# A change to a kernel

A Trainium2 kernel in Tile for eight cores. Each change is traced through the code before it is run; then its result is given, and at the end why.

## The inputs

From the reference program:

~~~python
D_MODEL = 1024
BATCH = 1
SEQ = 1024
DEPTH = 1
CHUNK = 64
N_META = 16
SWA_HEADS = 8
SWA_KV_HEADS = 2
SWA_HEAD_DIM = 64
SWA_WINDOW = 128
SWA_WIN_CHUNKS = SWA_WINDOW // CHUNK
MLA_HEADS = 4
MLA_NOPE = 128
MLA_ROPE = 64
MLA_V = 128
MLA_Q_LORA = 256
MLA_KV_LORA = 128
MLA_Q_BLOCK = 128
ROPE_BASE = 10000.0
REL_BUCKETS = 32
REL_MAX_DIST = 128
D_FF = 2816
EPS = 1e-6
NEG_INF = -1e30
SWA_Q_W = SWA_HEADS * SWA_HEAD_DIM
SWA_KV_W = SWA_KV_HEADS * SWA_HEAD_DIM
D_IN = SWA_Q_W + 2 * SWA_KV_W + MLA_Q_LORA + MLA_KV_LORA + MLA_ROPE
D_MIX_OUT = SWA_Q_W + MLA_HEADS * MLA_V
kernel_name = "hymba_swa_sink_mla_macaron"
_drawn_inputs = setup_float32
def setup_float32(seed: int = 0) -> dict:
    key = jax.random.key(0)
    ks = jax.random.split(key, 22)
    def nrm(k, shape, scale):
        return jax.random.normal(k, shape, jnp.float32) * scale
    def gain(k, shape):
        return 1.0 + 0.1 * jax.random.normal(k, shape, jnp.float32)
    return {
        "x": nrm(ks[0], (BATCH, SEQ, D_MODEL), 1.0),
        "meta_tokens": nrm(ks[1], (N_META, D_MODEL), 1.0),
        "g_ffn1": gain(ks[2], (DEPTH, D_MODEL)),
        "w1_gate": nrm(ks[3], (DEPTH, D_MODEL, D_FF), D_MODEL ** -0.5),
        "w1_up": nrm(ks[4], (DEPTH, D_MODEL, D_FF), D_MODEL ** -0.5),
        "w1_down": nrm(ks[5], (DEPTH, D_FF, D_MODEL), D_FF ** -0.5),
        "g_mix": gain(ks[6], (DEPTH, D_MODEL)),
        "w_in": nrm(ks[7], (DEPTH, D_MODEL, D_IN), D_MODEL ** -0.5),
        "sinks": nrm(ks[8], (DEPTH, SWA_HEADS), 1.0),
        "rel_bias": nrm(ks[9], (REL_BUCKETS, SWA_HEADS), 0.5),
        "g_q_lora": gain(ks[10], (DEPTH, MLA_Q_LORA)),
        "w_uq": nrm(ks[11], (DEPTH, MLA_Q_LORA, MLA_HEADS, MLA_NOPE + MLA_ROPE), MLA_Q_LORA ** -0.5),
        "g_kv_lora": gain(ks[12], (DEPTH, MLA_KV_LORA)),
        "w_uk": nrm(ks[13], (DEPTH, MLA_KV_LORA, MLA_HEADS, MLA_NOPE), MLA_KV_LORA ** -0.5),
        "w_uv": nrm(ks[14], (DEPTH, MLA_KV_LORA, MLA_HEADS, MLA_V), MLA_KV_LORA ** -0.5),
        "w_o": nrm(ks[15], (DEPTH, D_MIX_OUT, D_MODEL), D_MIX_OUT ** -0.5),
        "g_ffn2": gain(ks[16], (DEPTH, D_MODEL)),
        "w2_gate": nrm(ks[17], (DEPTH, D_MODEL, D_FF), D_MODEL ** -0.5),
        "w2_up": nrm(ks[18], (DEPTH, D_MODEL, D_FF), D_MODEL ** -0.5),
        "w2_down": nrm(ks[19], (DEPTH, D_FF, D_MODEL), D_FF ** -0.5),
        "g_final": gain(ks[20], (D_MODEL,)),
    }
def setup_float32(seed=0):
    import zlib
    import numpy as np
    out = dict(_drawn_inputs(seed))
    spreads = {}
    factors = {'sinks': 41.743, 'g_q_lora': 6.547, 'g_kv_lora': 4.594, 'rel_bias': 4.46, 'g_ffn2': 4.307}
    for name, (base, spread) in spreads.items():
        noise = np.random.default_rng([zlib.crc32(name.encode()), seed]).standard_normal(out[name].shape)
        drawn = base * np.exp(spread * noise) if base else spread * noise
        out[name] = __import__('jax').numpy.asarray(drawn.astype(out[name].dtype))
    for name, factor in factors.items():
        out[name] = (out[name] * factor).astype(out[name].dtype)
    return out
def setup_inputs():
    return {k: jnp.asarray(v).astype(jnp.bfloat16) for k, v in setup_float32(0).items()}
~~~

## The kernel

This version passes the check below. Parts that the changes do not touch are left out, as marked.

~~~python
import math
import ml_dtypes
import numpy as np
import concourse.bass as bass
import concourse.tile as tile
from concourse import mybir
from concourse.libnrt import PhysicalAddress, get_dma_mask_from_physical, logical_to_physical_core_id
BF = mybir.dt.bfloat16
F32 = mybir.dt.float32
F16 = mybir.dt.float16
ALU = mybir.AluOpType
ACTF = mybir.ActivationFunctionType
# ... lines 13 to 17 left out
NK = 1040
NB = 208
UW = 464
BIG = 60000.0
def input_shard_spec():
    return {
        "x": (None, PAIR, None),
        "meta_tokens": (PAIR, None),
        "w1_gate": (None, None, "hbm"),
        "w1_up": (None, None, "hbm"),
        "w1_down": (None, "hbm", None),
        "w2_gate": (None, None, "hbm"),
        "w2_up": (None, None, "hbm"),
# ... lines 31 to 36 left out
def _tables():
    inv = (np.float32(10000.0) ** (-np.arange(0, 64, 2, dtype=np.float32) / np.float32(64))).astype(np.float32)
    cs = np.zeros((8, 128, 130), np.float32)
    onehot = np.zeros((8, 32, UW), np.float32)
    bmask = np.zeros((8, 128, NB), np.float32)
    kmask = np.zeros((8, 2, NK), np.float32)
    for c in range(8):
# ... lines 44 to 46 left out
        cs[c] = np.concatenate([cos, cos, -sin, sin], axis=0)
# ... lines 48 to 61 left out
    return cs, onehot, bmask, kmask
def kernel(tc: tile.TileContext, ins: dict, outs: list) -> None:
    nc = tc.nc
    out = outs[0]
    cs_np, oh_np, bm_np, km_np = _tables()
    d_cs = nc.inline_tensor(cs_np, name="t_cs")
    d_oh = nc.inline_tensor(oh_np.astype(NPBF), name="t_oh")
    d_bm = nc.inline_tensor(bm_np.astype(NPBF), name="t_bm")
    d_km = nc.inline_tensor(km_np.astype(np.float16), name="t_km")
    d_id = nc.inline_tensor(np.eye(128).astype(NPBF), name="t_id")
    d_rev = nc.inline_tensor(np.eye(128)[::-1].copy().astype(NPBF), name="t_rev")
    ind = np.zeros((2, 512), np.float32)
    ind[0] = (np.arange(512) % 128 < 64)
# ... lines 75 to 80 stand in the diff
    with (
        tc.sbuf_pool(name="sb", bufs=1) as sb,
        tc.sbuf_pool(name="wk", bufs=2) as wk,
    ):
        def T(name, shape, dt=BF, tag=None):
            return sb.tile(shape, dt, name=name, tag=tag or name)
        ld = nc.sync.dma_start
        x2, mt = ins["x"][0], ins["meta_tokens"]
        xA, xB = T("xA", [128, 1024]), T("xB", [128, 1024])
        ident = T("ident", [128, 128])
        xm = T("xm", [4, 1024])
        g1b = T("g1b", [128, 8])
        tc.keep_in_program_order(nc.scalar.preload_act_table_set("natural_log_exp_and_others"))
# ... lines 94 to 106 stand in the diff
            for i in chunks:
                j0, w = GCH[i]
                for src, nm in ((wgate, "g"), (wup, "u")):
                    t = sb.tile([128, 8, w * 128], BF, name=f"w{n}{nm}{i}", tag=f"w{nm}{i}")
                    pat = "(p k) f -> p k f" if n == 1 else "(k p) f -> p k f"
                    ds.append(ld(t[:], src[0].rearrange(pat, k=8)[:, :, j0 * 128 : (j0 + w) * 128]))
                    ts[nm, i] = t
            return ts, ds
        def load_d(n, wdown):
            d, ds = [], []
            for i, (j0, w) in enumerate(DCH):
                t = sb.tile([128, w, 1024], BF, name=f"w{n}d{i}", tag=f"wd{i}")
                ds.append(ld(t[:], wdown[0, j0 * 128 : (j0 + w) * 128, :].rearrange("(j p) d -> p j d", p=128)))
                d.append(t)
            return d, ds
        def gpick(ts, nm, j):
            for i, (j0, w) in enumerate(GCH):
                if j0 <= j < j0 + w:
                    return ts[nm, i][:, :, (j - j0) * 128 : (j - j0 + 1) * 128]
        def dpick(ts, j):
            for t, (j0, w) in zip(ts, DCH):
                if j0 <= j < j0 + w:
                    return t[:, j - j0, :]
        relb, oh, bm = T("relb", [32, 8]), T("oh", [32, UW]), T("bm", [128, NB])
        gpid = nc.gpsimd.partition_id()
        def per_core(eng, t, d, p):
            eng.dma_start(t, d[:, :, :][bass.ds(p, 1)].rearrange("o p f -> (o p) f"))
# ... lines 134 to 141 stand in the diff
        xmo = T("xmo", [2, 1024])
        ld(xmo[:], mt[bass.ds(half * 2, 2), :])
        w1d, _ = load_d(1, ins["w1_down"])
        cs = T("cs", [128, 130], F32)
        per_core(nc.sync, cs[:], d_cs, pid)
        krx = T("krx", [66, NK], F16)
        per_core(nc.sync, krx[64:66], d_km, pid)
        qx = T("qx", [66, 512], F16)
        ld(qx[64:66], d_ind[:, :])
        fold = T("fold", [128, 128], F16)
        ld(fold[:], d_fold[:, :])
        rev = T("rev", [128, 128])
        ld(rev[:], d_rev[:, :])
        gb = T("gb", [128, 19])
        with nc.allow_non_contiguous_dma("small gains"):
            ld(gb[:, 0:8], ins["g_mix"][0].rearrange("(m p) -> p m", p=128))
            ld(gb[:, 8:16], ins["g_ffn2"][0].rearrange("(m p) -> p m", p=128))
            ld(gb[:, 16:18], ins["g_q_lora"][0].rearrange("(m p) -> p m", p=128))
            ld(gb[:, 18:19], ins["g_kv_lora"][0].rearrange("(m p) -> p m", p=128))
        win = T("win", [128, 8, 1216])
# ... lines 162 to 184 stand in the diff
        n2r = n2[:, 1]
        r2 = T("r2", [128, 1024])
        GROUP = [list(range(8))]
        def pair_send(cc, dst, src, sem):
            for arm in tc.SwitchCoreId([mybir.EngineType.Pool], n=128):
                me = arm.pa.phys
                pa = PhysicalAddress.from_phys(me ^ 1)
                cc.remote_dma(
                    dst, src, remote_sem=sem, pid=pa.pnc, routing_id=pa.rid,
                    dma_engine_mask=get_dma_mask_from_physical(me, me ^ 1),
# ... lines 195 to 204 stand in the diff
                return pool.tile(shape, dt, name=name, tag=tag, **kw)
            def rstd(r, ss, n):
                nc.scalar.activation(r, ss, ACTF.Ln, bias=epst[0 : ss.shape[0]], scale=1.0 / n)
# ... lines 208 to 271 stand in the diff
                    nc.tensor.matmul(pd[:], dpick(w1d, j)[:, m * 128 : (m + 1) * 128], hT[:, j, 130:260], start=j == 0, stop=j == 10)
                if m % 2:
                    nc.scalar.activation(s1[:, m, :], pd[:], ACTF.Copy, scale=0.5)
# ... lines 275 to 280 stand in the diff
            xmT = T("xmT", [128, 8, 2], F32)
            nc.vector.tensor_copy(xmT[:], pt[:])
# ... lines 283 to 370 stand in the diff
            psA_cm.__exit__(None, None, None)
        psS_cm = tc.psum_pool(name="psS", bufs=4, reuse_waits="tile")
        psS = psS_cm.__enter__()
        def t_tile(name, shape, dt=F32):
            return bank(psS, name, shape, dt, tag="t")
        def sc_tile(name, shape=[128, 2, 512]):
            return bank(psS, name, shape, F32, tag="sc", bufs=2)
        qa = T("qa", [128, 8, 128])
        nc.gpsimd.memset(qa[:], 0.0)
        rs8 = T("rs8", [128, 128], F32)
        nc.gpsimd.tensor_scalar(rs8[:], rs1[:, 0:128], 0.125, None, ALU.mult)
        vx, cm = T("vx", [128, 128]), T("cm", [128, 128], F16)
# ... lines 383 to 386 left out
        cqg, cqs = T("cqg", [128, 2, 128], F16), T("cqs", [128, 2, 128])
        qn, qt, ql = T("qn", [128, 4, 128], F16), T("qt", [128, 4, 128], F16), T("ql", [128, 4, 128], F16)
        rq, csq2 = T("rq", [128, 128], F32), T("csq2", [128, 128], F32)
        ckvR = ckvT[:].rearrange("p (r f) -> p r f", r=8)
        krR = krx[:].rearrange("p (r f) -> p r f", r=8)
        scale = 192.0 ** -0.5
        mixq, mix = T("mixq", [128, 1024]), T("mix", [128, 8, 128], tag="xmo")
        mx8, nm8, sm8, es8, ri8 = (T(n, [128, 8], F32) for n in ("mx8", "nm8", "sm8", "es8", "ri8"))
        psw = [T("psw%d" % a, [128, 4, 256], tag=("s1", "xown")[a]) for a in range(2)]
        for a in range(2):
            nc.gpsimd.memset(psw[a][:, :, NB:256], 0.0)
        ckv = T("ckv", [128, 9, 128], F16)
        pTs = [T("pTs%d" % a, [128, 4, 2, 128], tag=("sq1", "wkr")[a]) for a in range(2)]
        nmx, nms, sm, ri, mm = (T(n, [128, 4], F32) for n in ("nmx", "nms", "sm", "ri", "mm"))
        msb = T("msb", [128, 4, 16], F32)
        pm, pTm, ols = {}, {}, {}
        def proj2(name, c0, parts):
            p = t_tile(name, [128, 128])
            for i, n in enumerate(parts):
                for k in range(8):
                    nc.tensor.matmul(p[:], win[:, k, c0 : c0 + 128], n[:, k, 0:128], start=i + k == 0, stop=k == 7 and i == len(parts) - 1)
# ... lines 408 to 414 stand in the diff
        def swa_q(t):
            p = proj2("pqa", t * 128, (n1T,))
            nc.vector.tensor_tensor(qa[0:64, t, :], p[0:64], rs8[0:64], ALU.mult)
            nc.vector.tensor_tensor(qa[64:128, t + 4, :], p[64:128], rs8[64:128], ALU.mult)
        def q_norm():
            pqs = t_tile("pqs", [128, 128])
            for t in range(2):
                nc.tensor.matmul(pqs[:], ones[:], cqs[:, t, :], start=t == 0, stop=t == 1)
            rstd(rq[:], pqs[:], 256)
            nc.gpsimd.tensor_tensor(csq2[:], cs[:, 0:128], rq[:], ALU.mult)
        def q_nope():
            pn = t_tile("pn", [128, 4, 128])
            for h in range(4):
                for t in range(2):
                    nc.tensor.matmul(pn[:, h, :], wuq[:, t, h, 0:128], cqg[:, t, :], start=t == 0, stop=t == 1)
            nc.scalar.copy(qn[:], pn[:])
        def q_rope():
# ... lines 432 to 435 left out
            nc.vector.tensor_tensor(qt[:], pr[:], csq2[:].unsqueeze(1).to_broadcast([128, 4, 128]), ALU.mult)
        def q_latent():
            pl = t_tile("pl", [128, 4, 128])
            for h in range(4):
                nc.tensor.matmul(pl[:, h, :], wukT[:, h, :], qn[:, h, :], start=True, stop=True)
            nc.vector.tensor_tensor(ql[:], pl[:], rq[:].unsqueeze(1).to_broadcast([128, 4, 128]), ALU.mult)
        def q_fold():
            pqf = t_tile("pqf", [128, 512])
            nc.tensor.matmul(pqf[:], fold[:], qt[:].rearrange("p h q -> p (h q)"), start=True, stop=True)
            nc.scalar.copy(qx[0:64], pqf[0:64])
        def gathered():
            prev = (vpid + 7) % 8
            pv = kvall[:, bass.ds(prev, 1), :]
            nc.vector.tensor_copy(kband[:, 128:192], pv[:, 0, 0:64])
            nc.vector.tensor_copy(kband[:, 192:208].rearrange("p (r f) -> p r f", f=2), kvall[:, :, 64:66])
            nc.vector.tensor_copy(vx[:, 0:64], pv[:, 0, 66:130])
            nc.vector.tensor_copy(vx[:, 64:80].rearrange("p (r f) -> p r f", f=2), kvall[:, :, 130:132])
            nc.vector.tensor_copy(cm[:, 0:16].rearrange("p (r f) -> p r f", f=2), ckvR[:, :, 128:130])
        swt = {}
        def swa_scores(a):
            sc = sc_tile("sw").rearrange("p a (b c) -> p (a b) c", b=2)
            swt[a] = sc
            for i in range(4):
                nc.tensor.matmul(sc[:, i, 0:NB], rev[:], bias[:, 4 * a + i, :], start=True, stop=False)
                nc.tensor.matmul(sc[:, i, 0:NB], qa[:, 4 * a + i, :], kband[:], start=False, stop=True)
        def swa_exp(a):
            sc, c = swt[a], slice(4 * a, 4 * a + 4)
            nc.vector.tensor_reduce(mx8[:, c], sc[:, :, 0:NB], AX.X, ALU.max)
            nc.vector.tensor_tensor(mx8[:, c], mx8[:, c], snk[:, c], ALU.max)
            nc.vector.tensor_scalar(nm8[:, c], mx8[:, c], -1.0, None, ALU.mult)
            nc.gpsimd.tensor_tensor(es8[:, c], snk[:, c], nm8[:, c], ALU.add)
            for i in range(4):
                h = 4 * a + i
                nc.scalar.activation(psw[a][:, i, 0:NB], sc[:, i, 0:NB], ACTF.Exp, bias=nm8[:, h : h + 1])
            nc.scalar.activation(es8[:, c], es8[:, c], ACTF.Exp)
        def swa_turn(a):
            pt = t_tile("pts", [128, 4, 2, 128], BF)
            for i in range(4):
                for b in range(2):
                    nc.tensor.transpose(pt[:, i, b, :], psw[a][:, i, b * 128 : (b + 1) * 128], ident[:])
            nc.scalar.copy(pTs[a][:], pt[:])
        def swa_values(a):
# ... lines 478 to 482 left out
            nc.vector.tensor_tensor(sm8[:, c], pos[:, :, 64], es8[:, c], ALU.add)
            nc.vector.reciprocal(ri8[:, c], sm8[:, c])
            nc.vector.tensor_tensor(mixq[:, a * 256 : (a + 1) * 256].rearrange("p (h d) -> p h d", h=4), pos[:, :, 0:64],
                                    ri8[:, c].unsqueeze(2).to_broadcast([128, 4, 64]), ALU.mult)
        def swa_mix():
            pt = t_tile("ptmx", [128, 4, 128], BF)
            for k in range(4):
                nc.tensor.transpose(pt[:, k, :], mixq[:, k * 128 : (k + 1) * 128], ident[:])
            nc.vector.tensor_copy(mix[:, 0:4, :], pt[:])
        def turn_v():
            pt = t_tile("ptv", [128, 2, 128], BF)
            nc.tensor.transpose(pt[:, 0, :], vband[:, 0:128], ident[:])
            nc.tensor.transpose(pt[:, 1, :], vx[:], ident[:])
            nc.scalar.copy(vT[:, :, :, 0:64], pt[:].rearrange("p b (a d) -> p b a d", a=2))
        def turn_ckv():
            pt = t_tile("ptc", [128, 8, 128], F16)
            for i in range(8):
                nc.tensor.transpose(pt[:, i, :], ckvR[:, i, 0:128], identh[:])
            nc.vector.tensor_copy(ckv[:, 0:8, :], pt[:])
            pt = t_tile("ptc9", [128, 128], F16)
            nc.tensor.transpose(pt[:], cm[:], identh[:])
            nc.vector.tensor_copy(ckv[:, 8, :], pt[:])
        def mla_meta():
            pt = t_tile("ptms", [128, 4, 16])
            for h in range(4):
                o = pt[:, h, :].rearrange("p (r f) -> p r f", f=2)
                nc.tensor.matmul(o, ql[:, h, :], ckvR[:, :, 128:130], start=True, stop=False)
                nc.tensor.matmul(o, qx[:, h * 128 : (h + 1) * 128], krR[:, :, 128:130], start=False, stop=True)
            nc.vector.tensor_copy(msb[:], pt[:])
            nc.vector.tensor_reduce(mm[:], msb[:], AX.X, ALU.max)
        def mla_scores(h):
            sc = sc_tile("sc")
            hs = slice(h, h + 1)
# ... lines 516 to 519 left out
            nc.vector.tensor_reduce(nmx[:, hs], sc[:], AX.XY, ALU.max)
            nc.vector.tensor_scalar(nms[:, hs], nmx[:, hs], mm[:, hs], -scale, ALU.max, ALU.mult)
            p = T("p%d" % (h % 2), [128, 1152], F16)
            pm[h] = p
            nc.gpsimd.memset(p[:, NK:1152], 0.0)
            nc.scalar.activation(p[:, 1024:NK], msb[:, h, :], ACTF.Exp, bias=nms[:, hs], scale=scale)
            nc.scalar.activation(p[:, 0:1024].rearrange("p (a b) -> p a b", a=2), sc[:], ACTF.Exp, bias=nms[:, hs], scale=scale, accum_out=sm[:, hs])
        def mla_turn(h):
            p, hs = pm[h], slice(h, h + 1)
            pT = wk.tile([128, 9, 128], F16, name="pT", tag="pT")
            pTm[h] = pT
            pt = t_tile("ptp", [128, 8, 128], F16)
            for i in range(8):
                nc.tensor.transpose(pt[:, i, :], p[:, i * 128 : (i + 1) * 128], identh[:])
            p9 = t_tile("p9", [128, 128], F16)
            nc.tensor.transpose(p9[:], p[:, 1024:1152], identh[:])
            nc.vector.tensor_copy(pT[:, 0:8, :], pt[:])
            nc.vector.tensor_copy(pT[:, 8, :], p9[:])
            s2m = wk.tile([128, 1], F32, name="s2m", tag="s2m")
            nc.vector.tensor_reduce(s2m[:], p[:, 1024:NK], AX.X, ALU.add)
            nc.vector.tensor_tensor(sm[:, hs], sm[:, hs], s2m[:], ALU.add)
            nc.vector.reciprocal(ri[:, hs], sm[:, hs])
        def mla_values(h):
# ... lines 543 to 545 left out
            ols[h] = wk.tile([128, 128], BF, name="ol", tag="ol")
            nc.scalar.copy(ols[h][:], po[:])
        def mla_up(h):
            pu = t_tile("puv", [128, 128])
            nc.tensor.matmul(pu[:], ols[h][:], wuv[:, h, :], start=True, stop=True)
            nc.scalar.activation(mixq[:, 512 + h * 128 : 640 + h * 128], pu[:], ACTF.Copy, scale=ri[:, h : h + 1])
        def mla_mix(h):
            pt = t_tile("ptm2", [128, 128], BF)
            nc.tensor.transpose(pt[:], mixq[:, 512 + h * 128 : 640 + h * 128], ident[:])
            nc.vector.tensor_copy(mix[:, 4 + h, :], pt[:])
        pwo = []
        def wo_add(k, c):
            nc.tensor.matmul(pwo[c][:], mix[:, k, :], wo[:, k, c * 512 : (c + 1) * 512], start=k == 0, stop=k == 7)
        def residual(c):
# ... lines 560 to 566 stand in the diff
            swa_q(0)
            swa_q(1)
            q_norm()
            q_nope()
            swa_q(2)
            swa_q(3)
            q_rope()
            q_latent()
# ... lines 575 to 579 left out
        with tc.collective(replica_groups=GROUP, shared_outs=[n2r, r2[:], yall[:]], sems=9) as cc:
            s_n2, s_r2, *s_y = cc.sems
            with tc.manual_schedule(engines=ORDERED):
# ... lines 583 to 600 left out
                pwo.append(sc_tile("pwo0", [128, 512]))
# ... lines 602 to 612 left out
                pwo.append(sc_tile("pwo1", [128, 512]))
# ... lines 614 to 628 left out
            h2b = T("h2b", [128, 1024], tag="xB")
            nc.vector.tensor_copy(h2b[:, 0:512], pwo[0][:])
            nc.scalar.copy(h2b[:, 512:1024], pwo[1][:])
            ss2, r3 = T("ss2", [128, 2], F32), T("r3", [128, 1], F32)
            for c in range(2):
                j2 = wk.tile([128, 512], BF, name="j2", tag="jA")
                nc.scalar.activation(j2[:], h2b[:, c * 512 : (c + 1) * 512], ACTF.Square, accum_out=ss2[:, c : c + 1])
            n2u = T("n2u", [128, 8, 128], tag="n1T")
            for c in range(2):
                pt = t_tile("ptn", [128, 4, 128], BF)
                for m in range(4):
                    nc.tensor.transpose(pt[:, m, :], h2b[:, (4 * c + m) * 128 : (4 * c + m + 1) * 128], ident[:])
                nc.vector.tensor_tensor(n2u[:, 4 * c : 4 * c + 4, :], pt[:], gf2[:, 4 * c : 4 * c + 4].unsqueeze(2).to_broadcast([128, 4, 128]), ALU.mult)
            nc.vector.tensor_tensor(r3[:], ss2[:, 0:1], ss2[:, 1:2], ALU.add)
            rstd(r3[:], r3[:], 1024)
            tc.keep_in_program_order(nc.scalar.preload_act_table(ACTF.Silu))
            dg3 = T("dg3", [128, 128], F16)
            nc.vector.tensor_scalar(dg3[:], ident[:], r3[:], None, ALU.mult)
            pr3 = t_tile("pr3", [128, 128])
            nc.tensor.matmul(pr3[:], ones[:], dg3[:], start=True, stop=True)
            rs3 = T("rs3", [128, 128], F32)
            nc.vector.tensor_copy(rs3[:], pr3[:])
            for c in range(2):
                nc.vector.tensor_tensor(n2[:, 0, 4 * c : 4 * c + 4, :], n2u[:, 4 * c : 4 * c + 4, :],
                                        rs3[:].unsqueeze(1).to_broadcast([128, 4, 128]), ALU.mult)
            psS_cm.__exit__(None, None, None)
            psB_cm = tc.psum_pool(name="psB", bufs=8, reuse_waits="tile")
            psB = psB_cm.__enter__()
            pair_send(cc, n2r, n2[:, 0], s_n2)
            w2d, _ = load_d(2, ins["w2_down"])
            gfin = T("gfin", [128, 1024])
            gf_ap = ins["g_final"][:]
            ld(gfin[:], bass.AP(gf_ap.tensor, gf_ap.offset, [[0, 128], [1, 1024]]))
            h2h = T("h2h", [128, 11, 256], tag="hT")
            def gu2(j, who):
                n = 256 if who is None else 128
                pg, pu = bank(psB, "pg2", [128, n]), bank(psB, "pu2b", [128, n])
                g, u = gpick(w2, "g", j), gpick(w2, "u", j)
                for w, p in ((g, pg), (u, pu)):
# ... lines 668 to 670 left out
                sg = wk.tile([128, 256], F32, name="sg2", tag="sg")
                if who == 0:
                    gs = wk.tile([128, 2, 128], F32, name="gs", tag="gs")
# ... lines 674 to 679 left out
                c0 = 0 if who is None else who * 128
# ... lines 681 to 699 left out
            hg = T("hg", [128, 1024], F32)
# ... lines 701 to 716 left out
            for arm in tc.SwitchCoreId([mybir.EngineType.Pool], n=256):
                node, rank = arm.node_id_4, arm.logical % 8
                phys = [logical_to_physical_core_id(arm.logical - rank + r, node, trn_type="TRN2") for r in range(8)]
                if rank == 0:
                    for r in range(1, 8):
                        inc = bin(get_dma_mask_from_physical(phys[r], phys[0])).count("1")
                        cc.wait_inc(s_y[r - 1], inc, acquire=[yall[:, r, :]])
                else:
                    pa = PhysicalAddress.from_phys(phys[0], node_id=node)
                    cc.remote_dma(
                        yall[:, rank, :], y[:], remote_sem=s_y[rank - 1], pid=pa.pnc, routing_id=pa.rid,
# ... lines 728 to 734 left out
~~~

## The check

Each version is built for the chip and then run in the instruction-level simulator with its race detector on. The run must end, and the outputs must be finite and agree with the reference within bounds. A version can fail by a data race, a semaphore race, a deadlock, NaN or inf, wrong values, a read of memory that it has not written, or a refusal by the build. The simulator fills memory that was never written with NaN and refuses most reads of bytes that still belong to an earlier tile. Tile gives a tile its slot at its first write; tiles of one tag take their slots in the order in which the code first writes them, while other ready work may be reordered; a deadlock over slots is found when the kernel is built.

## Change 1, to the kernel above

~~~diff
--- before.py
+++ after.py
@@ -75,6 +75,7 @@
     ind[1] = 1 - ind[0]
     d_fold = nc.inline_tensor(np.tile(np.eye(64), (2, 2)).astype(np.float16), name="t_fold")
     d_ind = nc.inline_tensor((BIG * ind).astype(np.float16), name="t_ind")
+    ORDERED = {mybir.EngineType.PE, mybir.EngineType.DVE, mybir.EngineType.Activation}
     sync_dep = mybir.DependencyInfo(mybir.DependencyClass.Sync, mybir.DependencyReason.DATA)
     def after(dma, gate):
         tc.add_manual_dep(dma.ins, gate.ins.name, sync_dep, reason="load order")
@@ -94,13 +95,13 @@
         ld(xA[:], x2[0:128, :])
         ld(ident[:], d_id[:, :])
         ld(xB[:], x2[128:256, :])
-        ld(xm[:], mt[:, :])
-        ld(g1b[:], ins["g_ffn1"][0].rearrange("(p k) -> p k", k=8))
+        nc.gpsimd.dma_start(g1b[:], ins["g_ffn1"][0].rearrange("(p k) -> p k", k=8))
+        nc.gpsimd.dma_start(xm[:], mt[:, :])
         vpid = nc.vector.partition_id()
         vhalf = vpid % 2
         pid = nc.sync.partition_id()
         half = pid % 2
-        GCH = [(0, 2), (2, 3), (5, 3), (8, 3)]
+        GCH = [(0, 1), (1, 1), (2, 3), (5, 3), (8, 3)]
         DCH = [(0, 3), (3, 4), (7, 4)]
         def load_gu(n, wgate, wup, chunks):
             ts, ds = {}, []
@@ -134,8 +135,8 @@
         nc.gpsimd.dma_start(relb[:], ins["rel_bias"][:, :])
         per_core(nc.gpsimd, oh[:], d_oh, gpid)
         per_core(nc.gpsimd, bm[:], d_bm, gpid)
-        w1, _ = load_gu(1, ins["w1_gate"], ins["w1_up"], range(2))
-        w1x, _ = load_gu(1, ins["w1_gate"], ins["w1_up"], [2, 3])
+        w1, _ = load_gu(1, ins["w1_gate"], ins["w1_up"], range(3))
+        w1x, _ = load_gu(1, ins["w1_gate"], ins["w1_up"], [3, 4])
         w1.update(w1x)
         xown = T("xown", [128, 1024])
         ld(xown[:], x2[bass.ds(half * 128, 128), :])
@@ -162,23 +163,18 @@
         win_src = ins["w_in"][0].rearrange("(k p) n -> p k n", p=128)
         ld(win[:, :, 512:1216], win_src[:, :, 512:1216])
         wuq = T("wuq", [128, 2, 4, 192])
-        ld(wuq[:], ins["w_uq"][0].rearrange("(k p) h e -> p k h e", p=128))
         wuk = T("wuk", [128, 4, 128])
-        ld(wuk[:], ins["w_uk"][0])
         snk = T("snk", [128, 8])
-        sk_ap = ins["sinks"][:, :]
-        ld(snk[:], bass.AP(sk_ap.tensor, sk_ap.offset, [[0, 128], [1, 8]]))
         epst = T("epst", [128, 1], F32)
         nc.vector.memset(epst[:], EPS)
         g1 = T("g1", [128, 8], F32)
-        nc.gpsimd.tensor_copy(g1[:], g1b[:])
         identh = T("identh", [128, 128], F16)
-        nc.vector.tensor_copy(identh[:], ident[:])
+        nc.gpsimd.tensor_copy(identh[:], ident[:])
         ident2, ones = T("ident2", [128, 128]), T("ones", [128, 128])
         nc.gpsimd.memset(ones[:], 1.0)
         gf = T("gf", [128, 19], F32)
         gmix, gf2, gq, gkv = gf[:, 0:8], gf[:, 8:16], gf[:, 16:18], gf[:, 18:19]
-        r1, s1 = T("r1", [128, 8, 130]), T("s1", [128, 8, 130])
+        r1 = T("r1", [128, 8, 130])
         ckvT = T("ckvT", [128, NK], F16)
         kvall = T("kvall", [128, 8, 132])
         n2 = T("n2", [128, 2, 8, 128])
@@ -195,10 +191,10 @@
                 )
             cc.wait_inc(sem, 16, acquire=[dst])
         with tc.collective(
-            replica_groups=GROUP, shared_outs=[r1[:], ckvT[:], krx[0:64], kvall[:]], sems=2,
+            replica_groups=GROUP, shared_outs=[r1[:], ckvT[:], krx[0:64], kvall[:]], sems=4,
         ) as cc:
-            s_r1, s_kv = cc.sems
-            psA_cm = tc.psum_pool(name="psA", bufs=8, reuse_waits="tile")
+            s_r1, s_kv, s_kr, s_ck = cc.sems
+            psA_cm = tc.psum_pool(name="psA", bufs=7, reuse_waits="tile")
             psA = psA_cm.__enter__()
             def bank(pool, name, shape, dt=F32, tag="b", bufs=None):
                 kw = {} if bufs is None else {"bufs": bufs}
@@ -208,64 +204,104 @@
                 nc.scalar.activation(r, r, ACTF.Exp, scale=-0.5)
             warm = T("warm", [128, 512], tag="sq1")
             nc.vector.memset(warm[:], 0.0)
-            pwm = bank(psA, "pwm", [128, 512])
-            for _ in range(17):
+            pwm = bank(psA, "pwm", [128, 512], tag="x", bufs=1)
+            for _ in range(6):
                 nc.tensor.matmul(pwm[:], warm[:, 0:128], warm[:], start=True, stop=True)
+            xT = T("xT", [128, 8, 260], tag="hg")
+            xnT = T("xnT", [128, 8, 260], F16)
+            rsx = T("rsx", [128, 260], F32, tag="qn")
             jA, jV = wk.tile([128, 512], BF, name="jA", tag="jA"), wk.tile([128, 512], BF, name="jV", tag="jV")
             ssx, rx = T("ssx", [128, 2, 3], F32), T("rx", [128, 3], F32)
-            nc.vector.memset(ssx[:], 1.0)
-            for i, (src, n) in enumerate(((xA, 128), (xB, 128), (xm, 4))):
+            dgA, dgB, dgm = T("dgA", [128, 128], F16), T("dgB", [128, 128], F16), T("dgm", [4, 4], F16)
+            onesh = T("onesh", [128, 128], F16)
+            nc.gpsimd.memset(onesh[:], 1.0)
+            split = lambda t: t.rearrange("p k (h c) -> p k h c", h=2)
+            row = lambda t: t.rearrange("p (h c) -> p h c", h=2)
+            def squares(i, src, n):
                 nc.scalar.activation(jA[0:n], src[:, 0:512], ACTF.Square, accum_out=ssx[0:n, 0, i : i + 1])
                 nc.vector.scalar_tensor_tensor(jV[0:n], src[:, 512:1024], 1.0, src[:, 512:1024], ALU.mult, ALU.mult, accum_out=ssx[0:n, 1, i : i + 1])
-            nc.vector.tensor_tensor(rx[:], ssx[:, 0, :], ssx[:, 1, :], ALU.add)
-            rstd(rx[:], rx[:], 1024)
-            dgA, dgB, dgm = T("dgA", [128, 128], F16), T("dgB", [128, 128], F16), T("dgm", [4, 4], F16)
-            nc.vector.tensor_scalar(dgA[:], ident[:], rx[:, 0:1], None, ALU.mult)
-            nc.vector.tensor_scalar(dgB[:], ident[:], rx[:, 1:2], None, ALU.mult)
-            nc.vector.tensor_scalar(dgm[:], ident[0:4, 0:4], rx[0:4, 2:3], None, ALU.mult)
+            with tc.manual_schedule(engines=ORDERED):
+                nc.vector.memset(ssx[:], 1.0)
+                squares(0, xA, 128)
+                nc.vector.tensor_copy(g1[:], g1b[:])
+                ptx = [bank(psA, "ptx", [128, 2, 2, 128], BF) for _ in range(4)]
+                for h, src in ((0, xA), (1, xB)):
+                    for k in range(8):
+                        nc.tensor.transpose(ptx[k // 2][:, k % 2, h, :], src[:, k::8], ident[:])
+                ptm = bank(psA, "ptm", [128, 8, 2, 2], BF)
+                for k in range(8):
+                    nc.tensor.transpose(ptm[:, k].rearrange("p a b -> p (a b)"), xm[:, k::8], ident[0:4, 0:4])
+                gk = g1[:].unsqueeze(2).unsqueeze(3)
+                for i in range(4):
+                    dst = split(xT[:, 2 * i : 2 * i + 2, :])[:, :, :, 0:128]
+                    if i % 2:
+                        for k in range(2):
+                            nc.scalar.activation(dst[:, k], ptx[i][:, k], ACTF.Copy, scale=g1[:, 2 * i + k : 2 * i + k + 1])
+                    else:
+                        nc.vector.tensor_tensor(dst, ptx[i][:], gk[:, 2 * i : 2 * i + 2].to_broadcast([128, 2, 2, 128]), ALU.mult)
+                        if i == 0:
+                            nc.vector.tensor_tensor(split(xT[:])[:, :, :, 128:130], ptm[:], gk.to_broadcast([128, 8, 2, 2]), ALU.mult)
+                squares(1, xB, 128)
+                squares(2, xm, 4)
+                nc.vector.tensor_tensor(rx[:], ssx[:, 0, :], ssx[:, 1, :], ALU.add)
+                rstd(rx[:], rx[:], 1024)
+                tc.keep_in_program_order(nc.scalar.preload_act_table(ACTF.Silu))
+                nc.vector.tensor_scalar(dgA[:], ident[:], rx[:, 0:1], None, ALU.mult)
+                nc.vector.tensor_scalar(dgB[:], ident[:], rx[:, 1:2], None, ALU.mult)
+                nc.vector.tensor_scalar(dgm[:], ident[0:4, 0:4], rx[0:4, 2:3], None, ALU.mult)
+            def normalise_x():
+                prs = bank(psA, "prs", [128, 260], tag="x", bufs=1)
+                nc.tensor.matmul(prs[:, 0:128], onesh[:], dgA[:], start=True, stop=True)
+                nc.tensor.matmul(row(prs)[:, :, 128:130], onesh[0:4, :], dgm[:], start=True, stop=True)
+                nc.tensor.matmul(prs[:, 130:258], onesh[:], dgB[:], start=True, stop=True)
+                nc.vector.tensor_copy(rsx[:], prs[:])
+                nc.gpsimd.tensor_tensor(split(xnT[:])[:, :, :, 128:130], split(xT[:])[:, :, :, 128:130],
+                                        row(rsx)[:, :, 128:130].unsqueeze(1).to_broadcast([128, 8, 2, 2]), ALU.mult)
+                for k in range(8):
+                    nc.vector.scalar_tensor_tensor(row(xnT[:, k, :])[:, :, 0:128], ptx[k // 2][:, k % 2], g1[:, k : k + 1],
+                                                   row(rsx)[:, :, 0:128], ALU.mult, ALU.mult)
             bias = T("bias", [128, 8, NB])
-            pb = bank(psA, "pb", [8, UW])
-            nc.tensor.matmul(pb[:], relb[:], oh[:], start=True, stop=True)
-            ub = T("ub", [8, UW])
-            nc.scalar.copy(ub[:], pb[:])
-            ud = tc.dram_tile([8, UW], BF, name="ud")
-            nc.gpsimd.dma_start(ud[:, :], ub[:])
-            with nc.allow_non_contiguous_dma("toeplitz"):
-                for c0, n, o in ((0, 128, 64), (128, 64, 0), (192, 16, 320)):
-                    nc.gpsimd.dma_start(bias[:, :, c0 : c0 + n], bass.AP(ud.tensor, ud.offset + o, [[1, 128], [UW, 8], [1, n]]))
-            nc.gpsimd.tensor_tensor(bias[:], bias[:], bm[:].unsqueeze(1).to_broadcast([128, 8, NB]), ALU.add)
-            xnT = T("xnT", [128, 8, 260], F16)
-            pt = bank(psA, "ptm", [128, 8, 2, 2])
-            for k in range(8):
-                nc.tensor.matmul(pt[:, k].rearrange("p a b -> p (a b)"), xm[:, k::8], dgm[:], start=True, stop=True)
-            nc.vector.tensor_tensor(
-                xnT[:].rearrange("p k (h c) -> p k h c", h=2)[:, :, :, 128:130], pt[:],
-                g1[:].unsqueeze(2).unsqueeze(3).to_broadcast([128, 8, 2, 2]), ALU.mult)
-            for k in range(8):
-                pt = bank(psA, "ptx", [128, 2, 128])
-                nc.tensor.matmul(pt[:, 0, :], xA[:, k::8], dgA[:], start=True, stop=True)
-                nc.tensor.matmul(pt[:, 1, :], xB[:, k::8], dgB[:], start=True, stop=True)
-                dst = xnT[:, k, :].rearrange("p (h c) -> p h c", h=2)[:, :, 0:128]
-                if k % 2:
-                    nc.scalar.activation(dst, pt[:], ACTF.Copy, scale=g1[:, k : k + 1])
+            def relative_bias():
+                pb = bank(psA, "pb", [8, UW], tag="x", bufs=1)
+                nc.tensor.matmul(pb[:], relb[:], oh[:], start=True, stop=True)
+                ub = T("ub", [8, UW], tag="qt")
+                nc.vector.tensor_copy(ub[:], pb[:])
+                ud = tc.dram_tile([8, UW], BF, name="ud")
+                nc.gpsimd.dma_start(ud[:, :], ub[:])
+                with nc.allow_non_contiguous_dma("toeplitz"):
+                    for c0, n, o in ((0, 128, 64), (128, 64, 0), (192, 16, 320)):
+                        nc.gpsimd.dma_start(bias[:, :, c0 : c0 + n], bass.AP(ud.tensor, ud.offset + o, [[1, 128], [UW, 8], [1, n]]))
+            hT = T("hT", [128, 11, 260])
+            def gate_up(w, j, x, name):
+                p = bank(psA, name, [128, 260])
+                for k in range(8):
+                    nc.tensor.matmul(p[:], gpick(w1, w, j)[:, k, :], x[:, k, :], start=k == 0, stop=k == 7)
+                return p
+            def hidden(j, pg, pu, raw):
+                sg = wk.tile([128, 260], F32, name="sg", tag="sg")
+                if raw:
+                    gs = T("gs1_%d" % j, [128, 2, 260], F32, tag="s1")
+                    nc.vector.tensor_tensor(gs[:, 0], pg[:], rsx[:], ALU.mult)
+                    nc.vector.tensor_tensor(gs[:, 1], pu[:], rsx[:], ALU.mult)
+                    pg, pu = gs[:, 0], gs[:, 1]
                 else:
-                    nc.vector.tensor_scalar(dst, pt[:], g1[:, k : k + 1], None, ALU.mult)
-            tc.keep_in_program_order(nc.scalar.preload_act_table(ACTF.Silu))
-            hT = T("hT", [128, 11, 260])
-            for j in range(11):
-                pg, pu = bank(psA, "pg", [128, 260]), bank(psA, "pu", [128, 260])
-                g, u = gpick(w1, "g", j), gpick(w1, "u", j)
-                for k in range(8):
-                    nc.tensor.matmul(pg[:], g[:, k, :], xnT[:, k, :], start=k == 0, stop=k == 7)
-                for k in range(8):
-                    nc.tensor.matmul(pu[:], u[:, k, :], xnT[:, k, :], start=k == 0, stop=k == 7)
-                sg = wk.tile([128, 260], F32, name="sg", tag="sg")
-                nc.scalar.activation(sg[:], pg[:], ACTF.Silu)
+                    pg, pu = pg[:], pu[:]
+                nc.scalar.activation(sg[:], pg, ACTF.Silu)
                 nc.vector.tensor_tensor(hT[:, j, bass.ds(vhalf * 130, 130)], sg[:, 0:130], pu[:, 0:130], ALU.mult)
                 nc.vector.tensor_tensor(hT[:, j, bass.ds(130 - vhalf * 130, 130)], sg[:, 130:260], pu[:, 130:260], ALU.mult)
+            with tc.manual_schedule(engines=ORDERED):
+                first = [[gate_up(w, 0, xT, "p" + w) for w in "gu"]]
+                normalise_x()
+                first.append([gate_up(w, 1, xT, "p" + w) for w in "gu"])
+                for j in range(2):
+                    hidden(j, *first[j], True)
+                relative_bias()
+                for j in range(2, 11):
+                    hidden(j, gate_up("g", j, xnT, "pg"), gate_up("u", j, xnT, "pu"), False)
             tc.keep_in_program_order(nc.scalar.preload_act_table_set("natural_log_exp_and_others"))
             nc.gpsimd.tensor_copy(gf[:], gb[:])
             nc.gpsimd.tensor_scalar(ident2[:], ident[:], 2.0, None, ALU.mult)
+            s1 = T("s1", [128, 8, 130])
             for m in range(8):
                 pd = bank(psA, "pdp", [128, 130])
                 for j in range(11):
@@ -275,6 +311,7 @@
                 else:
                     nc.vector.tensor_scalar(s1[:, m, :], pd[:], 0.5, None, ALU.mult)
             pair_send(cc, r1[:], s1[:], s_r1)
+            nc.gpsimd.tensor_tensor(bias[:], bias[:], bm[:].unsqueeze(1).to_broadcast([128, 8, NB]), ALU.add)
             pt = bank(psA, "ptmo", [128, 8, 2], BF)
             for k in range(8):
                 nc.tensor.transpose(pt[:, k, :], xmo[:, k * 128 : (k + 1) * 128], ident[0:2, 0:2])
@@ -283,88 +320,94 @@
             nc.vector.tensor_tensor(r1[:, :, 128:130], r1[:, :, 128:130], xmT[:], ALU.add)
             n1T, n1L = T("n1T", [128, 8, 130]), T("n1L", [128, 8, 130], tag="xm")
             h1b, sq1 = T("h1b", [128, 8, 130]), T("sq1", [128, 8, 130])
-            for m in range(8):
-                pd = bank(psA, "pdo", [128, 130])
-                for j in range(11):
-                    nc.tensor.matmul(pd[:], dpick(w1d, j)[:, m * 128 : (m + 1) * 128], hT[:, j, 0:130], start=j == 0, stop=False)
-                nc.tensor.matmul(pd[:, 0:128], xown[:, m * 128 : (m + 1) * 128], ident2[:], start=False, stop=True)
-                h = wk.tile([128, 130], F32, name="h1", tag="h1", bufs=3)
-                gate = nc.vector.scalar_tensor_tensor(h[:], pd[:], 0.5, r1[:, m, :], ALU.mult, ALU.add)
-                gate1 = gate if m == 0 else gate1
-                nc.scalar.activation(n1T[:, m, :], h[:], ACTF.Copy, scale=gmix[:, m : m + 1])
-                nc.scalar.activation(sq1[:, m, :], h[:], ACTF.Square)
-                nc.vector.scalar_tensor_tensor(n1L[:, m, :], h[:], gmix[:, m : m + 1], n1T[:, m, :], ALU.mult, ALU.subtract)
-                nc.gpsimd.tensor_copy(h1b[:, m, :], h[:])
-            qld = []
-            for h in range(8):
-                c0 = (h % 4) * 128 + (h // 4) * 64
-                qld.append(ld(win[:, :, c0 : c0 + 64], win_src[:, :, h * 64 : (h + 1) * 64]))
-            for d in qld:
-                after(d, gate1)
             wkr, wqr = T("wkr", [128, 8, 128]), T("wqr", [128, 2, 4, 128])
             nc.gpsimd.tensor_copy(wkr[:, :, 0:64], win[:, :, 1152:1216])
             nc.gpsimd.tensor_copy(wkr[:, :, 64:96], win[:, :, 1184:1216])
             nc.gpsimd.tensor_copy(wkr[:, :, 96:128], win[:, :, 1152:1184])
+            def proj(name, lhs, parts=(n1T,)):
+                p = bank(psA, name, [128, 130])
+                for i, n in enumerate(parts):
+                    for k in range(8):
+                        nc.tensor.matmul(p[:], lhs(k), n[:, k, :], start=i + k == 0, stop=k == 7 and i == len(parts) - 1)
+                return p
+            rs1, css, rkv = T("rs1", [128, 130], F32), T("css", [128, 130], F32), T("rkv", [128, 130], F32)
+            kt, cr, csq = T("kt", [128, 130], F16), T("cr", [128, 130], F32), T("csq", [128, 130])
+            krs, ckvs, kvs = T("krs", [64, 130], F16), T("ckvs", [128, 130], F16), T("kvs", [128, 2, 66])
+            kband, vband = T("kband", [128, NB]), T("vband", [128, NB])
+            wukT = T("wukT", [128, 4, 128])
+            with tc.manual_schedule(engines=ORDERED):
+                hs = []
+                def low(m):
+                    nc.vector.scalar_tensor_tensor(n1L[:, m, :], hs[m][:], gmix[:, m : m + 1], n1T[:, m, :], ALU.mult, ALU.subtract)
+                for m in range(8):
+                    pd = bank(psA, "pdo", [128, 130])
+                    for j in range(11):
+                        nc.tensor.matmul(pd[:], dpick(w1d, j)[:, m * 128 : (m + 1) * 128], hT[:, j, 0:130], start=j == 0, stop=False)
+                    nc.tensor.matmul(pd[:, 0:128], xown[:, m * 128 : (m + 1) * 128], ident2[:], start=False, stop=True)
+                    h = wk.tile([128, 130], F32, name="h1", tag="h1", bufs=4)
+                    hs.append(h)
+                    gate = nc.vector.scalar_tensor_tensor(h[:], pd[:], 0.5, r1[:, m, :], ALU.mult, ALU.add)
+                    gate1 = gate if m == 0 else gate1
+                    nc.scalar.activation(n1T[:, m, :], h[:], ACTF.Copy, scale=gmix[:, m : m + 1])
+                    nc.scalar.activation(sq1[:, m, :], h[:], ACTF.Square)
+                    if m:
+                        low(m - 1)
+                    nc.gpsimd.tensor_copy(h1b[:, m, :], h[:])
+                low(7)
+                pss = bank(psA, "pss", [128, 130])
+                for m in range(8):
+                    nc.tensor.matmul(pss[:], ones[:], sq1[:, m, :], start=m == 0, stop=m == 7)
+                rstd(rs1[:], pss[:], 1024)
+                nc.gpsimd.tensor_tensor(css[:], cs[:], rs1[:], ALU.mult)
+                pc = proj("pc", lambda k: win[:, k, 1024:1152], (n1T, n1L))
+                nc.vector.tensor_tensor(cr[:], pc[:], rs1[:], ALU.mult)
+                nc.scalar.activation(csq[:], cr[:], ACTF.Square)
+                pkv = [proj("pkv", lambda k: win[:, k, c0 : c0 + 128]) for c0 in (512, 640)]
+                pcs = bank(psA, "pcs", [128, 130])
+                nc.tensor.matmul(pcs[:], ones[:], csq[:], start=True, stop=True)
+                for i in range(2):
+                    nc.vector.tensor_tensor(kvs[:, i, :], pkv[i][:, 64:130], rs1[:, 64:130], ALU.mult)
+                rstd(rkv[:], pcs[:], 128)
+                pk = proj("pk", lambda k: wkr[:, k, :])
+                nc.vector.tensor_tensor(kband[:, 0:128], pkv[0][:, 0:128], rs1[:, 0:128], ALU.mult)
+                gate2 = nc.vector.scalar_tensor_tensor(ckvs[:], cr[:], gkv, rkv[:], ALU.mult, ALU.mult)
+                nc.vector.tensor_tensor(kt[:], pk[:], css[:], ALU.mult)
+                pkf = bank(psA, "pkf", [128, 130])
+                nc.tensor.matmul(pkf[:], fold[:], kt[:], start=True, stop=True)
+                nc.scalar.copy(krs[:], pkf[0:64])
+                nc.vector.tensor_tensor(vband[:, 0:128], pkv[1][:, 0:128], rs1[:, 0:128], ALU.mult)
+            qld = [ld(wuk[:], ins["w_uk"][0]), ld(wuq[:], ins["w_uq"][0].rearrange("(k p) h e -> p k h e", p=128))]
+            for h in range(8):
+                c0 = (h % 4) * 128 + (h // 4) * 64
+                qld.append(ld(win[:, :, c0 : c0 + 64], win_src[:, :, h * 64 : (h + 1) * 64]))
+            sk_ap = ins["sinks"][:, :]
+            qld.append(ld(snk[:], bass.AP(sk_ap.tensor, sk_ap.offset, [[0, 128], [1, 8]])))
+            for d in qld:
+                after(d, gate1)
+            pw = bank(psA, "pw", [128, 512], BF)
+            for h in range(4):
+                nc.tensor.transpose(pw[:, h * 128 : (h + 1) * 128], wuk[:, h, :], ident[:])
+            nc.scalar.copy(wukT[:], pw[:].rearrange("p (h n) -> p h n", h=4))
             nc.gpsimd.tensor_copy(wqr[:, :, :, 0:64], wuq[:, :, :, 128:192])
             nc.gpsimd.tensor_copy(wqr[:, :, :, 64:96], wuq[:, :, :, 160:192])
             nc.gpsimd.tensor_copy(wqr[:, :, :, 96:128], wuq[:, :, :, 128:160])
-            pw = bank(psA, "pw", [128, 1024], BF)
-            for h in range(4):
-                nc.tensor.transpose(pw[:, h * 128 : (h + 1) * 128], wuk[:, h, :], ident[:])
-            wukT = T("wukT", [128, 4, 128])
-            nc.scalar.copy(wukT[:], pw[:, 0:512].rearrange("p (h n) -> p h n", h=4))
-            def proj(name, lhs, w=130, parts=(n1T,)):
-                p = bank(psA, name, [128, w])
-                for i, n in enumerate(parts):
-                    for k in range(8):
-                        nc.tensor.matmul(p[:], lhs(k), n[:, k, 0:w], start=i + k == 0, stop=k == 7 and i == len(parts) - 1)
-                return p
-            pk = proj("pk", lambda k: wkr[:, k, :])
-            pss = bank(psA, "pss", [128, 130])
-            for m in range(8):
-                nc.tensor.matmul(pss[:], ones[:], sq1[:, m, :], start=m == 0, stop=m == 7)
-            rs1 = T("rs1", [128, 130], F32)
-            rstd(rs1[:], pss[:], 1024)
-            pc = proj("pc", lambda k: win[:, k, 1024:1152], 130, (n1T, n1L))
-            css = T("css", [128, 130], F32)
-            nc.gpsimd.tensor_tensor(css[:], cs[:], rs1[:], ALU.mult)
-            kt = T("kt", [128, 130], F16)
-            cr = T("cr", [128, 130], F32)
-            nc.vector.tensor_tensor(cr[:], pc[:], rs1[:], ALU.mult)
-            nc.vector.tensor_tensor(kt[:], pk[:], css[:], ALU.mult)
-            csq = T("csq", [128, 130])
-            nc.scalar.activation(csq[:], cr[:], ACTF.Square)
-            kvs = T("kvs", [128, 2, 66])
-            kband, vband = T("kband", [128, NB]), T("vband", [128, NB])
-            for i, (c0, dst) in enumerate(((512, kband), (640, vband))):
-                p = proj("pkv", lambda k: win[:, k, c0 : c0 + 128])
-                nc.vector.tensor_tensor(kvs[:, i, :], p[:, 64:130], rs1[:, 64:130], ALU.mult)
-                nc.vector.tensor_tensor(dst[:, 0:128], p[:, 0:128], rs1[:, 0:128], ALU.mult)
-            pkf = bank(psA, "pkf", [128, 130])
-            nc.tensor.matmul(pkf[:], fold[:], kt[:], start=True, stop=True)
-            krs = T("krs", [64, 130], F16)
-            nc.scalar.copy(krs[:], pkf[0:64])
-            pcs = bank(psA, "pcs", [128, 130])
-            nc.tensor.matmul(pcs[:], ones[:], csq[:], start=True, stop=True)
-            rkv = T("rkv", [128, 130], F32)
-            rstd(rkv[:], pcs[:], 128)
-            ckvs = T("ckvs", [128, 130], F16)
-            gate2 = nc.vector.scalar_tensor_tensor(ckvs[:], cr[:], gkv, rkv[:], ALU.mult, ALU.mult)
-            cc.remote_dma_broadcast_einops(
-                krx[0:64].rearrange("p (r f) -> p r f", r=8), krs[:], remote_sem=s_kv, repeat="R p f -> S p R f")
-            cc.remote_dma_broadcast_einops(
-                kvall[:], kvs[:].rearrange("p a b -> p (a b)"), remote_sem=s_kv, repeat="R p f -> S p R f")
-            cc.remote_dma_broadcast_einops(
-                ckvT[:].rearrange("p (r f) -> p r f", r=8), ckvs[:], remote_sem=s_kv, repeat="R p f -> S p R f")
-            cc.wait_inc(s_kv, 48, acquire=[ckvT[:], krx[0:64], kvall[:]])
+            for dst, src, sem in (
+                (kvall[:], kvs[:].rearrange("p a b -> p (a b)"), s_kv),
+                (ckvT[:].rearrange("p (r f) -> p r f", r=8), ckvs[:], s_ck),
+                (krx[0:64].rearrange("p (r f) -> p r f", r=8), krs[:], s_kr),
+            ):
+                cc.remote_dma_broadcast_einops(dst, src, remote_sem=sem, repeat="R p f -> S p R f")
+            cc.wait_inc(s_kv, 16, acquire=[kvall[:]])
+            cc.wait_inc(s_ck, 16, acquire=[ckvT[:]])
+            cc.wait_inc(s_kr, 16, acquire=[krx[0:64]])
             wuv = T("wuv", [128, 4, 128])
-            w2, w2ds = load_gu(2, ins["w2_gate"], ins["w2_up"], [0])
+            w2, w2ds = load_gu(2, ins["w2_gate"], ins["w2_up"], [0, 1])
             w2ds.append(ld(wuv[:], ins["w_uv"][0]))
             wo = T("wo", [128, 8, 1024])
             wo_src = ins["w_o"][0].rearrange("(t p) n -> p t n", p=128)
             w2ds.append(ld(wo[:, 0:4, :], wo_src[:, 0:4, :]))
             w2ds.append(ld(wo[:, 4:8, :], wo_src[:, 4:8, :]))
-            w2x, ds = load_gu(2, ins["w2_gate"], ins["w2_up"], [1, 2, 3])
+            w2x, ds = load_gu(2, ins["w2_gate"], ins["w2_up"], [2, 3, 4])
             w2.update(w2x)
             for d in w2ds + ds:
                 after(d, gate2)
@@ -408,7 +451,7 @@
             return p
         def latent_q(t):
             p = proj2("pq", 768 + t * 128, (n1T, n1L))
-            cqr = wk.tile([128, 128], F32, name="cqr", tag="h1", bufs=3)
+            cqr = wk.tile([128, 128], F32, name="cqr", tag="h1", bufs=4)
             nc.vector.tensor_tensor(cqr[:], p[:], rs1[:, 0:128], ALU.mult)
             nc.scalar.activation(cqg[:, t, :], cqr[:], ACTF.Copy, scale=gq[:, t : t + 1])
             nc.scalar.activation(cqs[:, t, :], cqr[:], ACTF.Square)
@@ -560,7 +603,6 @@
             for m in range(4):
                 nc.tensor.matmul(pwo[c][:, m * 128 : (m + 1) * 128], h1b[:, 4 * c + m, 0:128], ident[:], start=False, stop=False)
         yall = T("yall", [128, 8, 1024], tag="win")
-        ORDERED = {mybir.EngineType.PE, mybir.EngineType.DVE, mybir.EngineType.Activation}
         with tc.manual_schedule(engines=ORDERED):
             latent_q(0)
             latent_q(1)
~~~

### Trace

1. Hunks in order.
   - (a) `ORDERED` moves to the top; its old line goes.
   - (b) `g1b` and `xm` load from the Pool queue; `GCH` becomes `[(0, 1), (1, 1), (2, 3), (5, 3), (8, 3)]`.
   - (c) `load_gu` calls use `range(3)` and `[3, 4]`.
   - (d) `wuq`, `wuk` and `snk` loads leave; `g1` and `identh` copies change place or engine; the `s1` tile leaves.
   - (e) `sems=4`; `psA` has 7 "b" buffers, and tag "x" gets 1.
   - (f) The front is rewritten: `xT` (tag "hg"), `rsx` ("qn"), `ub` ("qt"), `gs1_*` ("s1"), new `onesh`, raw gate/up for j=0,1.
   - (g) The bias add moves behind `pair_send`.
   - (h) The projection phase is put in a manual order; `h1` gets 4 buffers; the late loads return with `after(d, gate1)`.
   - (i) Three broadcasts use three semaphores.
   - (j) `cqr` takes `bufs=4`.

2. Name order. `ORDERED` is now set before both new `manual_schedule` uses and the two old ones. The list covers j=0, 1, 2-4, 5-7, 8-10, so `gpick` finds every j once. Chunk tags "wg0".."wu4" are used alike by w1 and w2, and w2 loads `[0, 1]` then `[2, 3, 4]`: all five.

3. PSUM space: 7 "b" banks plus 1 "x" bank is 8, the whole of PSUM. Trips through "b": `ptx` takes 4, `ptm` the fifth, `pg`/`pu` of j=0 the sixth and seventh. The pair for j=1 needs two released. Could PE wait on DVE while DVE waits on PE? PE order is j=0 matmuls, `prs`, j=1 matmuls. `normalise_x` on DVE needs `prs`, which precedes the j=1 matmuls, and it is the last reader of `ptx`. `ptm` was freed by the `if i == 0` multiply. No cycle closes. Tag "x" runs `pwm`, `prs`, `pb`; `prs` is drained by `tensor_copy(rsx[:], prs[:])`, which needs nothing later.

4. Transposes. `ptx` is [128,2,2,128] BF, 1024 bytes, inside a bank. Source and identity are BF, so the output dtype matches. `ptm[:, k]` is 4 elements at byte 8k: even count and 4-byte start, so the two-slot write that the Trainium skill's PSUM page describes puts every element in place. None accumulates.

5. Layout. `xA[:, k::8]` puts feature 8p+k on partition p, and w1 loads with `"(p k) f -> p k f"`, the same. `g1[p,k]` agrees. For i=0 `dst` covers k=0,1, columns 0:128 and 130:258; i=3 covers k=6,7. Columns 128:130 and 258:260 come from `ptm`, meta 0,1 for h=0 and 2,3 for h=1. Hence all 260 columns of `xT` are written before `gate_up(w, 0, xT, ...)`.

6. `prs`. Columns 0:128, then `row(prs)[:, :, 128:130]` = 128,129,258,259, then 130:258. All 260 are covered. Each matmul is `start=True, stop=True`; a later one clears bits, not data, and no column is accumulated. Is the middle one well shaped? The output is [128,2,2] and the moving operand `dgm[:]` is [4,4]: four columns each. A builder check on shape, rather than on size, would refuse here. The Trainium skill does not say; the element counts agree and no line printed shows such a check. This stays a residual risk.

7. Values of the front. j=0,1: gate and up on unnormalised x, then both multiplied by `rsx` before Silu and the product; the factor is per column, so it commutes with the contraction. j≥2: `xnT` = ptx × g1 × rsx from DVE, meta columns from Pool out of `xT` × `rsx`. Pool touches SBUF only. The DVE instructions have one PSUM input each. `rx` rows beyond 4 in column 2 hold the memset 1.0s, so Ln meets no NaN.

8. Shared tags. `rsx` 1040 bytes against `qn` 1024; `xT` 4160 against `hg` 4096; `ub` 928 against `qt` 1024; `gs1` 2080 = `s1` 2080. Each older tile is written before the newer one in code order: `gs1_0`, `gs1_1`, then `s1 = T("s1", ...)` after the loop, then `psw0`. `hidden(1)` reads `gs1_1` on ACT and DVE before `s1` is written, and Tile holds the write on the release. Growth is `onesh` 256, `h1` 520, small rounding, less `ub`'s own 928: about level.

9. ACT order: squares, two Copies, squares, Ln, Exp, then the Silu preload, then Silu. `nc.vector.tensor_copy(ub...)` keeps the bias off ACT. The natural-log set returns after the loop, before `rstd(rs1...)`. No function runs under a wrong set by the printed order.

10. Bias. The add stands after the `pair_send` wait on Pool. Could the wait starve something that the partner needs? The partner needs this core's `s1`, and the remote DMA comes before `cc.wait_inc(sem, 16, ...)`; Pool work feeding `s1` precedes by dependence. The first reader of `bias`, `swa_scores`, comes after the add. Closed.

11. `h1` ring. At m=4, `h` takes the slot of m=0; `low(0)` ran at m=1. At m=7 it needs m=3, read by `low(3)` at m=4. ACT and Pool reads of m=3 also lie earlier, so no wait runs forward. `gate1` is bound at m=0.

12. Projection order. PE: `pss`, `pc`, `pkv`×2, `pcs`, `pk`, `pkf`. DVE: `cr`, two `kvs`, `kband`, `ckvs`, `kt`, `vband`. ACT: rs1, `csq`, rkv, `krs`. `pcs` needs `csq`, which needs `cr`, which needs `pc`: backwards only. `pkf` needs `kt`, which stands behind `ckvs` on DVE; `ckvs` needs rkv, which needs `pcs`, ahead of `pk` on PE. Seven banks hold `pss` to `pkf`; each reuses a drained `pdo` or older bank. The two `pkv` results stay live across `pcs` and `pk` without exceeding seven.

13. Late loads. `wuk` and `wuq` are issued before the `pw` transposes and the `wqr` copies, `snk` before the attention; the q columns of `win` (0:512) are disjoint from 512:1216, which the projections read. `gate1` needs no DMA queued after it on SP, so the queue's stall ends.

14. Semaphores. Before, three broadcasts to one semaphore met 48, so 16 each. Now `s_kv`, `s_ck`, `s_kr` each get one broadcast per sender and a wait of 16 acquiring that destination. `cc.sems` unpacks four for `sems=4`. One wait can no longer be met by another tensor's increments, so this is stricter than before.

15. Weighing. No order, slot, count or value failure was found. The riskiest new access is the strided meta write into `prs` with its [2,2] against [4] shape; equal element counts close it on the printed lines. Next is the reuse of `ptx` banks by the j=1 pair, closed by `normalise_x()` standing before `first.append`. The forecast is a pass.

Verdict before the run: it passes the check (chance of passing: 83 in 100).

### Result

The version passed the check.

## Why change 1 passed

A near version deadlocked:

~~~text
concourse.bass_interp.DeadlockException: Deadlock detected!
Tile pu_299 (needed by I-300, InstMatmult from kernel.py::278) is waiting for a slot of tag 'b' of pool 'psA' (bufs=7); all of that tag's slots are held by pg_272, pg_290, ptx_220, ptx_221, ptx_222, ptx_223, pu_281.
Tile p0_1425 (needed by I-1426, InstMemset from kernel.py::566) is waiting for a slot of tag 'p0' (without tag= or offset=, a tile's tag is its name) of pool 'sb' (bufs=1); all of that tag's slots are held by p0_1341.
[cut]
~~~

From that version to this one:

~~~diff
--- before.py
+++ after.py
@@ -291,6 +291,7 @@
                 nc.vector.tensor_tensor(hT[:, j, bass.ds(130 - vhalf * 130, 130)], sg[:, 130:260], pu[:, 130:260], ALU.mult)
             with tc.manual_schedule(engines=ORDERED):
-                first = [[gate_up(w, j, xT, "p" + w) for w in "gu"] for j in range(2)]
+                first = [[gate_up(w, 0, xT, "p" + w) for w in "gu"]]
                 normalise_x()
+                first.append([gate_up(w, 1, xT, "p" + w) for w in "gu"])
                 for j in range(2):
                     hidden(j, *first[j], True)
@@ -376,8 +377,4 @@
                 nc.scalar.copy(krs[:], pkf[0:64])
                 nc.vector.tensor_tensor(vband[:, 0:128], pkv[1][:, 0:128], rs1[:, 0:128], ALU.mult)
-                pw = bank(psA, "pw", [128, 512], BF)
-                for h in range(4):
-                    nc.tensor.transpose(pw[:, h * 128 : (h + 1) * 128], wuk[:, h, :], ident[:])
-                nc.scalar.copy(wukT[:], pw[:].rearrange("p (h n) -> p h n", h=4))
             qld = [ld(wuk[:], ins["w_uk"][0]), ld(wuq[:], ins["w_uq"][0].rearrange("(k p) h e -> p k h e", p=128))]
             for h in range(8):
@@ -388,4 +385,8 @@
             for d in qld:
                 after(d, gate1)
+            pw = bank(psA, "pw", [128, 512], BF)
+            for h in range(4):
+                nc.tensor.transpose(pw[:, h * 128 : (h + 1) * 128], wuk[:, h, :], ident[:])
+            nc.scalar.copy(wukT[:], pw[:].rearrange("p (h n) -> p h n", h=4))
             nc.gpsimd.tensor_copy(wqr[:, :, :, 0:64], wuq[:, :, :, 128:192])
             nc.gpsimd.tensor_copy(wqr[:, :, :, 64:96], wuq[:, :, :, 160:192])
~~~

The version could most easily have broken over tag "b" of `psA`, now `bufs=7`. Four slots hold `ptx`, and these stay live until the `scalar_tensor_tensor` reads in `normalise_x`. The j=0 `pg` and `pu` take two more. The slot that `ptm` gives back is the only other one, so the j=1 pair needs one `ptx` slot as well.

`manual_schedule(engines=ORDERED)` fixes the order on PE and DVE. Here `normalise_x()` stands before `first.append(...)`, so the `prs` matmuls precede the j=1 matmuls on PE. DVE can then make `rsx`, read `ptx` and free its slots.

The near version built both pairs first, with `for j in range(2)`. Its message shows the result: `pu_299` waits while `pg_272`, `pg_290`, `ptx_220` to `ptx_223` and `pu_281` hold all seven slots. The `ptx` tiles wait for `prs`, which is queued on PE behind the matmul that needs `pu_299`. The gate and up tiles wait for `hidden`, later still. The `p0_1425` wait is likely a consequence, as the build stuck earlier. The second hunk, which moves the `pw` transposes behind the load of `wuk` that they read, is a separate repair: the printed part of the message names no `pw` tile.

The deciding rule comes from the message and the code: a tile's first write needs a free slot, and what frees that slot must not stand behind that write on an ordered engine.

On a chip. No chip run of this version is shown, and a pass in the simulator leaves that open.

The trace in hindsight. Step 3 decided it: it counted seven slots and placed `prs` before the j=1 matmuls, which is the first of the two differences between the versions and the one that removes the deadlock.

Step 2 is false in "both new `manual_schedule` uses": the change adds three, around `squares`, `first` and `hs`.

Step 7 is false in "hold the memset 1.0s": `ssx` holds 1.0, and `rx` sums two of them to 2.0 before `rstd`; Ln stays finite.

Step 9 is false in "two Copies": the odd `i` are 1 and 3 and each runs `for k in range(2)`, so ACT does four Copies; its conclusion about the table sets stands.

Step 10 is false in "the `pair_send` wait on Pool": `wait_inc` there executes nothing and holds no engine; this core's later uses of the acquired `r1` wait for the count, and the bias add on Pool does not use `r1`, so the marker did not hold it.

Step 14 is false in "stricter than before": the old wait of 48 was met only when all three tensors had arrived, so no tensor's readers could start on another's increments; the split waits let each tensor's readers start as soon as that tensor is in.

Step 6 rested on a guess about a builder's shape check; the pass settles that the build accepts `prs`'s [2,2] output against four moving columns.

To carry over. Where a change reorders matmuls under a manual engine order and shrinks a PSUM tag, count the tag's live tiles at each first write, and check that the instruction freeing the next slot does not depend on anything queued behind that write on the same engine.
